# A change to a kernel

A Trainium2 kernel in raw Bass. Each change is traced through the code before it is run; then its result is given, and at the end why.

## The inputs

From the reference program:

~~~python
D_MODEL = 1024
BATCH = 1
SEQ = 512
DEPTH = 1
DEC_BATCH = 8
DEC_SEQ = 8
PAST_LEN = 4096
PAGE_SIZE = 128
N_META = 16
D_LRU = 1024
LRU_BLOCKS = 16
LRU_BW = D_LRU // LRU_BLOCKS
LRU_CONV = 4
LRU_C = 8.0
ML_HEADS = 4
D_ML = 1024
ML_DH = D_ML // ML_HEADS
MLSTM_CHUNK = 64
D_FF = 2816
FFN_CONV = 3
N_IN = D_LRU + 4 * D_ML + 2 * ML_HEADS + 2 * D_MODEL
EPS = 1e-6
kernel_name = "hawk_mlstm_parallel_gated_convffn_step"
~~~

The reference program's inputs, by name, type and shape:

~~~text
x_prompt: float32 [1, 512, 1024]
x_sample: float32 [8, 8, 1024]
state_lru_conv: float32 [1, 8, 3, 1024]
state_lru_h: float32 [1, 8, 1024]
state_mlstm_C: float32 [1, 8, 4, 256, 256]
state_mlstm_n: float32 [1, 8, 4, 256]
state_mlstm_m: float32 [1, 8, 4]
state_ffn_conv: float32 [1, 8, 2, 5632]
meta_tokens: float32 [16, 1024]
norm1_g: float32 [1, 1024]
w_in: float32 [1, 1024, 7176]
b_in: float32 [1, 7176]
lru_conv_w: float32 [1, 4, 1024]
lru_conv_b: float32 [1, 1024]
lru_w_r: float32 [1, 16, 64, 64]
lru_b_r: float32 [1, 1024]
lru_w_i: float32 [1, 16, 64, 64]
lru_b_i: float32 [1, 1024]
lru_lambda: float32 [1, 1024]
mlstm_head_g: float32 [1, 1024]
w_branch_a: float32 [1, 1024, 1024]
w_branch_b: float32 [1, 1024, 1024]
w_out: float32 [1, 1024, 1024]
norm2_g: float32 [1, 1024]
w_up: float32 [1, 1024, 5632]
ffn_conv_w: float32 [1, 3, 5632]
ffn_conv_b: float32 [1, 5632]
w_down: float32 [1, 2816, 1024]
final_g: float32 [1024]
~~~

## The kernel

This version passes the check below. Parts that the changes do not touch are left out, as marked.

~~~python
import numpy as np
import concourse.bass as bass
from concourse import mybir
from contextlib import ExitStack
F32 = mybir.dt.float32
F32R = mybir.dt.float32r
ALU = mybir.AluOpType
ACT = mybir.ActivationFunctionType
AX = mybir.AxisListType
ds = bass.ds
D = 1024
P = 128
KT = D // P
SEQ, META = 512, 16
TP = SEQ + META
NB, LS = 8, 8
T = TP + NB * LS
M0 = META - 2
HALF = M0 + 2 * P
BEGIN = 512 - HALF
HALF_D = T // 2
TD = T - META
TT = -(-T // P)
# ... lines 24 to 27 left out
LW, FW = 4, 3
FF = 2816
UPT = 2 * FF // P
HK = FF // P // 2
# ... lines 32 to 40 left out
COL_GA = COL_F + HEADS
COL_GB = COL_GA + D
C_N1, C_N2, C_BIN, C_BGA, C_BGB, C_CW, C_CB, C_BR, C_BI = 0, 8, 16, 56, 64, 72, 104, 112, 120
C_LAM, C_HG, C_H0 = 128, 136, 144
C_NS, C_FCB, C_FG = 256, 320, 364
# ... lines 46 to 48 left out
NROW = 15
COL_GROUPS = ((0, 8), (8, NROW))
ROWS = [128, 80, 116, 88, 44, 96, 96] + [88] * 8
B_GATE, B_U, B_GA, B_HEAD0, B_WA = 0, 1, 9, 17, 25
# ... lines 53 to 57 left out
B_HALF = 2 * HK + 8
B_END = B_FFN + 2 * B_HALF
# ... lines 60 to 67 stand in the diff
GATE_W = 32 + HEADS
def job(n):
    f, part = n % 8, n // 8
    return (f, 0, SPLIT) if part == 0 else (f, SPLIT, T)
PARTS = (1, 2, 0, 3)
TILES, T_NEXT = {}, T_HEAD0
for h_ in range(-1, HEADS):
    names = [("proj", h_ + 1, n_) for n_ in range(8)]
    for name_ in names:
        TILES[name_] = T_NEXT
        T_NEXT += 1
# ... lines 79 to 88 stand in the diff
UGR = LW - 1 + LS
UW = US + UGR * NB
UN = UW - (LW - 1)
UH = UN // 2
# ... lines 93 to 98 stand in the diff
TW = TT * P
PAIR = 2 * LS
# ... lines 101 to 113 left out
TB = 4 * T
SLOT = 4 * HK * P
WS = P + 16
# ... lines 117 to 122 left out
CV_N = SEQ + UG * NB
# ... lines 124 to 139 left out
        self.eng, self.sem, self.base, self.n = eng, sem, 0, 0
# ... lines 141 to 144 left out
    def wait(self):
        self.eng.wait_ge(self.sem, self.base + self.n)
# ... lines 147 to 166 left out
def hybrid_layer(nc, a, o):
    w_in, b_in = a["w_in"][0], a["b_in"][0]
    ctx = ExitStack()
    with ctx:
        base = 16512
        def sb(name, shape, off, dt=F32):
            return nc.alloc_sbuf_tensor_at(name, shape, dt, offset=base + off)
        def sem(name):
            return ctx.enter_context(nc.semaphore(name))
        o_a = 6 * SLOT
        o_c = o_a + 16 * TB + LINE
        o_b = o_c + 8 * TB
        o_h = o_b + 8 * TB
        o_p = o_h + 85568
        stage = sb("stage", [P, 2, HK * P], 0)
        whi = sb("whi", [P, 2, HK * P], 2 * SLOT, F32R)
        wlo = sb("wlo", [P, 2, HK * P], 4 * SLOT, F32R)
        def shifted(name, off):
            return sb(name, [P, 8 * T + 2], off, F32R)[:, 2:].rearrange("p (k t) -> p k t", t=T)
        def early(x, kk, t1):
            return bass.AP(x.tensor, x.offset + T * kk - 2, [x.ap[0], [1, t1 + 2]])
# ... lines 188 to 190 left out
        xh, xl = x_split[:, 0:8], x_split[:, 8:16]
        merged = sb("merged", [P, 8, T], o_c)
        hb = sb("hb", [P, 8, T], o_b)
        gs = sb("gate_scratch", [HEADS, 6, T], o_b)
        sq_tok = [sb(f"sq_tok{j}", [P, D], o_b + 4 * D * j) for j in range(2)]
# ... lines 196 to 204 stand in the diff
        def head_slot(name, shape, off):
            return [sb(f"{name}{s}", shape, o_h + SB * s + off) for s in range(2)]
# ... lines 207 to 265 left out
        pr = sb("product", [P, TD], o_c + 3 * TB + 8 * D)
        whi3 = sb("whi_third", [P, HK * P], o_p - 2 * SLOT - 64, F32R)
# ... lines 268 to 275 stand in the diff
        def gate_rows_of(ap, j):
            return bass.AP(ap.tensor, ap.offset + 32 * j, [ap.ap[0], [HEADS, 2], [1, HEADS]])
        def spaced(w):
            return w[:, 0:KT * WS].rearrange("p (k m) -> p k m", m=WS)[:, :, 0:P]
        def packed(ap):
            return ap.rearrange("p (k m) -> p k m", m=P)
# ... lines 282 to 289 left out
        cols = sb("cols", [P, NROW * P], o_p)
        r = o_p + 512 * NROW
        ident = sb("ident", [P, P], r)
        ones = sb("ones", [P, P], r + 512)
# ... lines 294 to 304 left out
        lam = [misc[:, 40 + 8 * n:48 + 8 * n] for n in range(6)]
# ... lines 306 to 319 left out
        ring = ctx.enter_context(nc.psum_tensor("ring", [P, 2, 2, 512], F32))
        bank = ctx.enter_context(nc.psum_tensor("bank", [P, 4, 512], F32))
        wide = [ring[:, s].rearrange("p h t -> p (h t)") for s in range(2)]
# ... lines 323 to 330 left out
        def bank2(s):
            return bank[:, 2 * s:2 * s + 2].rearrange("p h t -> p (h t)")
        def of(z, t0=0, t1=T):
            return z[:, BEGIN + t0:BEGIN + t1]
        def of_down(z, t0, t1=T):
# ... lines 336 to 341 stand in the diff
            return (m0, HALF), (HALF, T)
        def ffn_out(n):
# ... lines 344 to 349 left out
        w_loaded = [sem("w_loaded0"), sem("w_loaded1")]
        w_hi, w_lo = sem("w_hi"), sem("w_lo")
        tile_done, tile_evicted = sem("tile_done"), sem("tile_evicted")
        x_in = [sem(f"x_in{i}") for i in range(TT)]
# ... lines 354 to 362 stand in the diff
        lam_abs, lam_exp, gate_abs, gate_exp, gates_ready = (
            sem("lam_abs"), sem("lam_exp"), sem("gate_abs"), sem("gate_exp"), sem("gates_ready"))
# ... lines 365 to 411 left out
        def _(sp):
            def kview(w, kt_):
                return w.rearrange("(k p) m -> p k m", p=P)
            def load(b, slot, src, c0, k0=0, kn=KT):
                sp.dma_start(stage[:, slot, 0:kn * P].rearrange("p (k m) -> p k m", m=P),
                             src.rearrange("(k p) m -> p k m", p=P)[:, k0:k0 + kn, c0]
                             ).then_inc(w_loaded[slot], 16)
            def stream(b0, src, c0):
                def pair(i):
                    for j in range(2):
                        b = b0 + 2 * i + j
                        sp.wait_ge(w_lo, b - 1)
# ... lines 424 to 427 left out
            def load_tile(dst, sems, i):
                if i == 0:
                    sp.dma_start(dst[0:META, 0], meta).then_inc(sems[0], 16)
                    sp.dma_start(dst[META:P, 0], xp[0:P - META]).then_inc(sems[0], 16)
                elif i < TT - 1:
                    sp.dma_start(dst[:, i], xp[P * i - META:P * i - META + P]).then_inc(sems[i], 16)
# ... lines 434 to 444 stand in the diff
            load(2, 0, w_in, slice(P, 2 * P))
            sp.wait_ge(bd_zero, 1)
            for hf in range(2):
                lo_, hi_ = slice(BW * hf, BW * hf + BW), slice(BW - BW * hf, 2 * BW - BW * hf)
                wr, wi = (a[n][0].rearrange("(p two) c d -> two c p d", two=2)[hf] for n in ("lru_w_r", "lru_w_i"))
# ... lines 450 to 455 stand in the diff
                    (2, 64, aview(a["ffn_conv_b"][0])), (2, 108, aview(a["final_g"])),
                    (3, 0, a["ffn_conv_w"][0, 0:2].rearrange("j (f c) -> (j f) c", c=P)),
                    (4, 0, aview(a["ffn_conv_w"][0, 2])),
                    (5, 0, a["state_lru_conv"][0, 0:4].rearrange("b j (f c) -> (b j f) c", c=P)),
# ... lines 460 to 473 stand in the diff
                return D * (1 + part) + DH * h + P * j
            def main_load(g):
                b = B_U + g
                sp.wait_ge(w_lo, b - 1)
                if g < 16:
                    c0 = P * g if g < 8 else COL_GA + P * (g - 8)
                    load(b, b % 2, w_in, slice(c0, c0 + P))
                elif g < 24:
                    c0 = head_col(g - 16)
                    load(b, b % 2, w_in, slice(c0, c0 + P))
                else:
# ... lines 485 to 490 stand in the diff
                sp.dma_start(us[p % 2][BW:P, :], uc[0:BW, p]).then_inc(us_in[p % 2], 16)
# ... lines 492 to 521 left out
            def head_load(n):
                b = B_HEAD + n
                if n < 8 * HEADS:
                    c0 = head_col(n)
                else:
                    c0 = COL_GB + P * (n - 8 * HEADS)
# ... lines 528 to 688 left out
        def _(pool):
# ... lines 690 to 705 left out
            st.wait()
            for b in range(NB):
                c0 = 2 * PAIR * (b // 2) + PAIR + LS * (b % 2)
# ... lines 709 to 713 left out
            st.wait()
            for j in range(1, 4):
                st(pool.memset(mask[2 * PAIR * j:2 * PAIR * j + PAIR, 1, :], NEG))
            st.wait()
            def lo(b, slot, n):
                pool.wait_ge(w_hi, b)
                pool.tensor_tensor(spaced(wlo[:, slot]), packed(stage[:, slot, 0:n]), spaced(whi[:, slot]).bitcast(F32),
                                   ALU.subtract).then_inc(w_lo, 1)
            def los(b0, n, size):
# ... lines 723 to 750 stand in the diff
            st(pool.memset(vt[1][:, :, DH:VW], 1.0))
            st(pool.memset(q[0][:, :, 0:M0], 0.0))
            st.wait()
# ... lines 754 to 756 left out
            pool.wait_ge(w_lo, B_WB + 2)
            los(B_WB + 2, B_FFN - B_WB - 2, D)
            for i in range(2 * B_HALF):
                b = B_FFN + i
                w_, l_ = ffn_weight(i)
                pool.wait_ge(w_hi, b)
                if i % B_HALF < 2 * HK:
                    pool.tensor_tensor(spaced(l_), packed(stage[:, b % 2, 0:D]), spaced(w_).bitcast(F32), ALU.subtract
                                       ).then_inc(w_lo, 1)
                else:
                    pool.tensor_tensor(l_, stage[:, b % 2, :], w_.bitcast(F32), ALU.subtract).then_inc(w_lo, 1)
        @block.scalar
        def _(act):
            st = Chain(act, act_step)
            def hi(b, slot, n, t, loaded):
                act.wait_ge(w_loaded[slot], loaded)
                if t is not None:
                    act.wait_ge(tile_done, t)
                act.activation(spaced(whi[:, slot]), packed(stage[:, slot, 0:n]), ACT.Copy).then_inc(w_hi, 1)
            def loads_of(b):
                return 16 * ((b + 1) // 2)
# ... lines 778 to 791 left out
            for r0, src in ((72, a["lru_conv_w"][0].rearrange("j (f c) -> (j f) c", c=P)),
                            (104, aview(a["lru_conv_b"][0])), (112, aview(a["lru_b_r"][0])),
                            (120, aview(a["lru_b_i"][0]))):
                act.dma_start(rows[r0:r0 + src.shape[0], 0], src).then_inc(rows_in[0], 16)
            def square_tile(i):
                n = P if i < TT - 1 else LAST
                act.wait_ge(x_in[i], 32 if i in (0, TT - 1) else 16)
                if i:
                    st.wait()
                st(act.activation(sq_tok[0][0:n, :], x_tok[0:n, i], ACT.Square, accum_out=ss[0:n, i:i + 1]))
                st.wait()
            def rms_of(i):
                n = P if i < TT - 1 else LAST
                if i % 2:
                    act.wait_ge(x_sq, i // 2 + 1)
                act.activation(rms[0:n, i:i + 1], ss[0:n, i:i + 1], ACT.Sqrt, scale=1.0 / D,
                               bias=eps[0:n]).then_inc(rms_done, 1)
# ... lines 809 to 832 stand in the diff
            act.activation(cols[:, C_N1:C_N1 + 8], ring_bank(3)[:, 0:8], ACT.Copy).then_inc(tile_evicted, 1)
# ... lines 834 to 872 stand in the diff
                if p:
# ... lines 874 to 882 left out
                st.wait()
                st(act.activation(th[p % 2][:, :], rg[:, :], ACT.Tanh, scale=negc[:, p:p + 1]))
            def lru_decay(p):
                act.activation(u[:, p, 0:UN], rg[:, :], ACT.Exp, scale=negc[:, p:p + 1]).then_inc(lru_exp, 1)
            def lru_root(p):
                act.wait_ge(lru_q, p + 1)
                act.activation(th[p % 2][:, :], th[p % 2][:, :], ACT.Sqrt, scale=-1.0).then_inc(lru_sq, 1)
# ... lines 890 to 895 left out
            def lru_period(g):
                for p in range(8):
                    if LRU_EXP[p] == g:
                        lru_decay(p)
                if g == LRU_EXP[7]:
                    act.wait_ge(gate_abs, 1)
                    act.activation(gs[:, 2, :], gs[:, 2, :], ACT.Exp, scale=-1.0).then_inc(gate_exp, 1)
                for p in range(8):
                    if LRU_ROOT[p] == g:
                        lru_root(p)
                for p in range(8):
                    if LRU_TURN[p] == g:
                        lru_sigmoids(p)
                for p in range(8):
                    if LRU_SPLIT[p] == g:
# ... lines 911 to 917 stand in the diff
                act.wait_ge(tile_evicted, t)
                act.activation(u[:, g, US:UW].rearrange("p (b l) -> p b l", l=UGR)[:, :, LW - 1:],
                               of(z, TP).rearrange("p (b l) -> p b l", l=LS), ACT.Identity, bias=bias
# ... lines 921 to 927 left out
            def project(n):
                h, part, j = n // 8, PARTS[n % 8 // 2], n % 2
# ... lines 930 to 940 left out
                bias = cols[:, C_BIN + 8 * (part + 1) + 2 * h + j:][:, 0:1]
                if part == 1 + 1 and h >= 2:
                    act.wait_ge(c_out[6 + j], 16 * (h - 1))
                if part in (1, 2):
# ... lines 945 to 948 left out
                    act.activation(late_pairs(dst[:, j, N0:TW]), grouped(of(z, N0), PAIR),
                                   ACT.Identity, bias=bias).then_inc(tile_evicted, 1)
# ... lines 951 to 954 left out
            def spread(h):
# ... lines 956 to 958 left out
                for c in range(TT):
                    wc = wt[s][:, P * c:P * c + P]
                    act.activation(wc, wc, ACT.Exp, bias=gT[:, 4 * c + h:4 * c + h + 1]).then_inc(w_done, 1)
                act.wait_ge(eg_in[s], 16 * (h // 2 + 1))
                act.activation(ebcs[s][:, :], ebcs[s][:, :], ACT.Exp).then_inc(e_done, 1)
            def gate_evict():
                act.wait_ge(gate_rows_in, 48)
                act.wait_ge(gate_summed, 1)
# ... lines 967 to 976 stand in the diff
                if g < 8:
                    evict_u(g)
                elif g < 16:
                    f = g - 8
                    if f == 0:
                        act.wait_ge(x_spill, 16)
# ... lines 983 to 985 left out
                elif g == 24:
                    act.wait_ge(lc_done, 1)
                    st(act.activation(conv_out[:, :], bank2(0)[0:27, :], ACT.Copy))
                    act.activation(h_out[:, :], bank2(1)[0:72, 0:P], ACT.Copy).then_inc(lc_ready, 1)
            act.wait_ge(gt_done, 1)
            act.activation(guard, bank[:, 3, 0:4 * TT], ACT.Exp, scale=-1.0).then_inc(guard_ready, 1)
# ... lines 992 to 1139 left out
        def _(dve):
            st = Chain(dve, dve_step)
            stt, ts, tt, cpy = dve.scalar_tensor_tensor, dve.tensor_scalar, dve.tensor_tensor, dve.tensor_copy
            def mul_add(out, in0, scalar, in1, op0=ALU.mult, op1=ALU.add):
                return stt(out=out, in0=in0, scalar=scalar, in1=in1, op0=op0, op1=op1)
            def square_tile(i, count):
                n = P if i < TT - 1 else LAST
                dve.wait_ge(x_in[i], 16 if i < TT - 1 else 32)
                dve.wait_ge(const_done, 2)
                if count:
                    dve.wait_ge(x_sq, count)
                stt(out=sq_tok[1][0:n, :], in0=x_tok[0:n, i], scalar=1.0, in1=x_tok[0:n, i], op0=ALU.mult,
                    op1=ALU.mult, accum_out=ss[0:n, i:i + 1]).then_inc(x_sq, 1)
            def rms_diag(i, roots):
                n = P if i < TT - 1 else LAST
# ... lines 1155 to 1204 stand in the diff
                st.link(dve.reciprocal(z2, z))
                st.link(tt(z, y, z2, ALU.mult))
# ... lines 1207 to 1215 left out
            dve.wait_ge(tile_evicted, T_COLS2 + 1)
            st(ts(qb, cols[:, C_BIN + 8:C_BIN + 16], 1.0 / 16, None, ALU.mult))
            for g in range(2):
                hist = cols[:, C_LC[g]:C_LC[g] + 96].rearrange("p (b l f) -> p f b l", l=LW - 1, f=8)
                for b in range(4):
                    q0 = US + UGR * (4 * g + b)
# ... lines 1222 to 1231 stand in the diff
                st.link(ts(lam[4], L_, -1.0, 0.0, ALU.mult, ALU.max))
                st.link(tt(lam[4], lam[4], lam[1], ALU.add))
# ... lines 1234 to 1240 stand in the diff
                st(cpy(ulast[:, f, :].rearrange("p (n l) -> p n l", l=LW - 1),
                       u[:, f, US - UGR:UW].rearrange("p (n l) -> p n l", l=UGR)[:, :, LS:]))
                st.link(ts(uc[:, f], u[:, f, 0:UN], w[0], cols[:, C_CB + f:C_CB + f + 1], ALU.mult, ALU.add))
                for m in range(1, LW - 1):
                    st.link(mul_add(uc[:, f], u[:, f, m:m + UN], w[m], uc[:, f]))
                mul_add(uc[:, f], u[:, f, LW - 1:UW], w[LW - 1], uc[:, f]).then_inc(conv_done, 1)
# ... lines 1247 to 1317 left out
            def gates_inter():
                A, M = yy, s4
# ... lines 1320 to 1677 left out
        def _(pe):
            def begin(t):
                if not isinstance(t, int) or t >= 2:
                    pe.wait_ge(tile_evicted, t - 1)
            def split_product(z, slot, kn, xh_, xl_, wait_k=None, ks=None, weight=None, m0=0):
                wh, wl = weight or (whi[:, slot], wlo[:, slot])
                for kk in ks or range(kn):
                    if wait_k:
                        wait_k(kk)
                    for m, (w, x) in enumerate(((wh, xh_), (wh, xl_), (wl, xh_))):
                        for t0, t1 in halves(m0):
                            x_ = x[:, kk, t0:t1] if t0 else early(x, kk, t1)
# ... lines 1690 to 1701 stand in the diff
            pe.transpose(ring_bank(3)[:, 0:8], rows[0:8, 0, :], ident[0:8, 0:8]).then_inc(tile_done, 1)
            def keep_clock(count):
# ... lines 1704 to 1712 stand in the diff
                f, t0, t1 = job(n)
                for i in tiles:
                    m = P if i < TT - 1 else LAST
                    pe.wait_ge(x_in[i], 32 if i in (0, TT - 1) else 16)
# ... lines 1717 to 1733 stand in the diff
                        last = pe.matmul(bank[32 * j:32 * j + 32, 2 + hf, 0:T // 2], gate_w[:, kk, :],
                                         x_raw[:, kk, T // 2 * hf:T // 2 * hf + T // 2], start=kk < 4, stop=kk >= 4,
                                         tile_position=(0, 32 * j), skip_group_check=True)
                last.then_inc(gate_psum, 1)
            def gate_sums():
                pe.wait_ge(gate_sel_ready, 1)
                pe.wait_ge(gate_scaled, 1)
                for hf in range(2):
# ... lines 1742 to 1750 stand in the diff
                    pe.wait_ge(tile_evicted, T_COLS + 1)
                turn(n, [0])
            for n in range(4):
                turn(n, [1]).then_inc(tile_done, 1)
            def rms_rows(part):
# ... lines 1756 to 1768 stand in the diff
                turn(n, tiles).then_inc(tile_done, 1)
            def late_turn(n):
# ... lines 1771 to 1800 stand in the diff
                if p:
# ... lines 1802 to 1808 stand in the diff
                        for hf in range(2):
                            last = pe.matmul(bank[:, 2 * g + hf, 0:UH], bd[g][:, p, :], uc[:, p, UH * hf:UH * hf + UH],
# ... lines 1811 to 1814 left out
                A, B = slice(0, BW), slice(BW, P)
                for hf in range(2):
                    c_ = slice(UH * hf, UH * hf + UH)
                    for g, k_, m_ in ((0, A, A), (0, B, B), (1, A, B), (1, B, A)):
                        x_ = us[p % 2][k_, c_] if g else uc[k_, p, c_]
# ... lines 1820 to 1832 stand in the diff
                    pe.wait_ge(w_lo, b + 1)
# ... lines 1834 to 1837 left out
                m0 = 0 if h < HEADS and PARTS[n // 2] in (1, 2) else M0
                last = split_product(wide[proj_slot(h, n)], b % 2, KT, xh, xl, ks=ks, m0=m0)
                if ks[-1] == KT - 1:
                    last.then_inc(tile_done, 1)
# ... lines 1842 to 2101 left out
~~~

## The check

Each version is built for the chip and then run in the instruction-level simulator with its race detector on. The run must end, and the outputs must be finite and agree with the reference within bounds. A version can fail by a data race, a semaphore race, a deadlock, NaN or inf, wrong values, a read of memory that it has not written, or a refusal by the build. The simulator fills memory that was never written with NaN and refuses most reads of bytes that still belong to an earlier tile. The race detector takes semaphore waits and drains, with what follows from them, as order. Queue order serves between TensorE's matmuls and transposes, except in the row-tile case below; on another engine it does not order a compute instruction's write after an earlier compute instruction's read, whatever the distance. It also counts as data races, when nothing orders them, two engines on one PSUM bank and 32-partition quadrant, reads included; two matmuls from different row tiles of one tiling mode into one bank and quadrant; and two Pool instructions in which different Q7 cores both read or both write the same 16 partitions, the cores being counted from each operand's start partition. A wait on an engine's compute instruction covers its earlier compute instructions. Most reads of SBUF or PSUM bytes last written under another tensor's name are refused, padding included.

## Change 1, to the kernel above

~~~diff
--- before.py
+++ after.py
@@ -60,8 +60,10 @@
 T_COLS = 0
 T_XN = 1
 XN = 16
-T_COLS2 = T_XN + XN
-T_U = T_COLS2 + 2
+RAW = 3
+T_RAW = T_XN + XN
+T_COLS2 = T_RAW + 2
+T_U = T_COLS2
 T_GA = T_U + 8
 T_HEAD0 = T_GA + 8
 SPLIT = 2 * P
@@ -79,10 +81,10 @@
     if h_ < 0:
         T_WA = T_NEXT
         T_NEXT += 8
-LRU_TURN = (3, 6, 9, 11, 13, 15, 17, 19)
-LRU_EXP = (4, 7, 10, 12, 14, 16, 18, 20)
-LRU_ROOT = (5, 8, 12, 14, 16, 18, 21, 21)
-LRU_SPLIT = (6, 9, 13, 15, 17, 19, 22, 23)
+LRU_TURN = (5, 7, 9, 11, 13, 15, 17, 19)
+LRU_EXP = (6, 8, 10, 12, 14, 16, 18, 20)
+LRU_ROOT = (8, 10, 12, 14, 16, 18, 21, 21)
+LRU_SPLIT = (9, 11, 13, 15, 17, 19, 22, 23)
 LRU_SWAP = (0, 6, 7, 9, 12, 14, 16, 18)
 U0 = LW - 1
 US = U0 + TP
@@ -93,6 +95,8 @@
 def proj_slot(h, n):
     return TILES["proj", h, n] % 2 if h else (T_HEAD0 + n) % 2
 def main_tile(g):
+    if g < 2:
+        return T_RAW + g
     if g < 16:
         return T_U + g
     return TILES["proj", 0, g - 16] if g < 24 else T_WA + g - 24
@@ -196,9 +200,9 @@
         resid = sb("resid", [P, 8, T], o_b)
         x_raw = sb("x_raw", [P, 8, T], o_c)
         diag = [sb(f"rms_diag{i}", [P, P], o_b + 8 * D + 512 * i) for i in range(TT)]
-        xn_full = [sb(f"xn_full{i}", [P, T - SPLIT], o_b + 8 * D + 512 * TT + 4 * (T - SPLIT) * i) for i in range(6)]
-        assert 8 * D + 512 * TT + 24 * (T - SPLIT) <= 8 * TB
+        assert 8 * D + 512 * TT <= 8 * TB
         x_tok = sb("x_tok", [P, TT, D], o_h)
+        xn = sb("xn", [P, 8, T], o_h)
         rrow = sb("rms_row", [P, T], o_h + 4 * D * TT)
         SB = 6 * TB + 10272 + 384
         assert 4 * D * TT + TB <= SB
@@ -268,8 +272,8 @@
         wlo3 = sb("wlo_third", [P, HK * P], o_p - SLOT - 64, F32R)
         assert r + 72 * UPT <= o_p - 2 * SLOT - 64
         gate_in_w = stage[:, 0, D + 296:D + 296 + 8 * KT].rearrange("p (k c) -> p k c", c=8)
-        gate_w = sb("gate_w", [P, KT, 32], o_p - 2 * SLOT - 64)
-        gate_sel = sb("gate_sel", [P, GATE_W], o_p - SLOT - 64)
+        gate_w = sb("gate_w", [P, KT, 32], o_b + 8 * D + 512 * TT)
+        gate_sel = sb("gate_sel", [P, GATE_W], o_b + 8 * D + 512 * TT + 128 * KT)
         gate_z = sb("gate_z", [P, T], o_b + 7 * TB)
         def by_halves(ap):
             return ap.rearrange("p (h t) -> p h t", h=2)
@@ -336,6 +340,10 @@
             return z[:, 512 - HALF_D + t0:512 - HALF_D + t1]
         def of_first(z, t0=0, t1=T):
             return z[:, SPLIT + t0:SPLIT + t1]
+        def z_raw(g):
+            return bank2(g)[:, SPLIT - BEGIN:] if g < 2 else wide[(T_U + g) % 2]
+        def spread_bank(part):
+            return ring[:, (T_U + 3) % 2, part]
         def ring_bank(n):
             return ring[:, n % 4 // 2, n % 2]
         def halves(m0):
@@ -354,9 +362,11 @@
         rows_in = [sem("rows_in0"), sem("rows_in1")]
         gate_rows_in, x2_in = sem("gate_in"), sem("x2_in")
         const_done, xn_hi = sem("const_done"), sem("xn_hi")
-        n1_in, gate_w_in, raw_done, diag_done, rb_psum, rb_ready, xn_lo, xn_lo_b, x_spill = (
-            sem("n1_in"), sem("gate_w_in"), sem("raw_done"), sem("diag_done"), sem("rb_psum"), sem("rb_ready"),
+        n1_in, gate_w_in, diag_done, rb_psum, rb_ready, xn_lo, xn_lo_b, x_spill = (
+            sem("n1_in"), sem("gate_w_in"), sem("diag_done"), sem("rb_psum"), sem("rb_ready"),
             sem("xn_lo"), sem("xn_lo_b"), sem("x_spill"))
+        xr_hi, xr_lo, xr_scaled, xn_scaled, x_used, u_ready = (
+            sem("xr_hi"), sem("xr_lo"), sem("xr_scaled"), sem("xn_scaled"), sem("x_used"), sem("u_ready"))
         rms_done, x_sq = sem("rms_done"), sem("x_sq")
         gate_sel_ready, gate_psum, gate_scaled, gate_summed, gate_evicted = (
             sem("gate_sel_ready"), sem("gate_psum"), sem("gate_scaled"), sem("gate_summed"), sem("gate_evicted"))
@@ -434,11 +444,13 @@
                 else:
                     sp.dma_start(dst[0:TAIL, i], xp[SEQ - TAIL:SEQ]).then_inc(sems[i], 16)
                     sp.dma_start(dst[TAIL:LAST, i], xs).then_inc(sems[i], 16)
-            for i in range(TT):
+            for i in range(2):
+                load_tile(x_tok, x_in, i)
+            load(1, 1, w_in, slice(0, P))
+            for i in range(2, TT):
                 load_tile(x_tok, x_in, i)
             sp.dma_start(gate_in_w, w_in.rearrange("(k p) m -> p k m", p=P)[:, :, COL_I:COL_I + 2 * HEADS]
                          ).then_inc(gate_w_in, 16)
-            load(1, 1, w_in, slice(0, P))
             def params(arrived, group):
                 for rtile, r0, src in group:
                     sp.dma_start(rows[r0:r0 + src.shape[0], rtile], src).then_inc(arrived, 16)
@@ -450,6 +462,8 @@
                 sp.dma_start(bd[0][lo_, :, lo_], wr).then_inc(bd_in, 16)
                 sp.dma_start(bd[1][lo_, 0:1, lo_], wi[:, 0:1]).then_inc(bd_in, 16)
                 sp.dma_start(bd[1][hi_, 1:8, lo_], wi[:, 1:8]).then_inc(bd_in, 16)
+            sp.wait_ge(w_lo, 1)
+            load(3, 1, w_in, slice(2 * P, 3 * P))
             params(rows_in[1], ((1, 0, aview(a["lru_lambda"][0])), (1, 8, aview(a["mlstm_head_g"][0])),
                     (1, 16, a["state_lru_h"][0].rearrange("b (f c) -> (b f) c", c=P)),
                     (2, 0, a["state_mlstm_n"][0].rearrange("b h (i c) -> (b h i) c", c=P)),
@@ -460,14 +474,12 @@
                     (6, 0, a["state_lru_conv"][0, 4:8].rearrange("b j (f c) -> (b j f) c", c=P))))
             sp.dma_start(rows[0:2 * UPT, 7:7 + NB],
                          a["state_ffn_conv"][0].rearrange("b j (f c) -> (j f) b c", c=P)).then_inc(rows_in[1], 16)
-            sp.wait_ge(w_lo, 2)
-            load(3, 1, w_in, slice(2 * P, 3 * P))
             sp.wait_ge(const_done, 2)
             sp.dma_start(gbias[:, 0:1], b_in[COL_I:COL_F].rearrange("(h o) -> h o", o=1)).then_inc(gate_rows_in, 16)
             sp.dma_start(gbias[:, 1:2], b_in[COL_F:COL_GA].rearrange("(h o) -> h o", o=1)).then_inc(gate_rows_in, 16)
             with nc.allow_non_contiguous_dma(reason="32 single values"):
                 sp.dma_start(mst, a["state_mlstm_m"][0].rearrange("b h -> h b")).then_inc(gate_rows_in, 16)
-            sp.wait_ge(raw_done, XN)
+            sp.wait_ge(tile_evicted, T_XN + XN)
             sp.dma_start(xdram, flat(x_raw[:, :, :])).then_inc(x_spill, 16)
             def head_col(n):
                 h, part, j = n // 8, PARTS[n % 8 // 2], n % 2
@@ -485,6 +497,8 @@
                     load(b, b % 2, a["w_branch_a"][0], slice(P * (g - 24), P * (g - 24) + P))
             def swap_halves(p):
                 sp.wait_ge(conv_done, p + 1)
+                if p <= 1:
+                    sp.wait_ge(xn_lo, 2)
                 if p >= 3:
                     sp.wait_ge(lru_ps, p - 1)
                 sp.dma_start(us[p % 2][0:BW, :], uc[BW:P, p]).then_inc(us_in[p % 2], 16)
@@ -723,28 +737,30 @@
                 with pool.Fori(0, n // 2) as i:
                     for j in range(2):
                         lo(b0 + 2 * i + j, (b0 + j) % 2, size)
-            def xn_low(n):
-                f, t0, t1 = job(n)
-                pool.wait_ge(xn_hi, n + 1)
-                pool.tensor_tensor(xl[:, f, t0:t1], xn_full[n % 6][:, 0:t1 - t0], xh[:, f, t0:t1].bitcast(F32),
-                                   ALU.subtract).then_inc(xn_lo, 1)
-            xn_low(0)
-            xn_low(1)
+            lo(1, 1, D)
             pool.wait_ge(gate_w_in, 16)
             pool.wait_ge(tile_evicted, T_COLS + 1)
             pool.tensor_tensor(gate_w[:, :, 0:2 * HEADS], gate_in_w,
                                cols[:, C_N1:C_N1 + KT].rearrange("p (k o) -> p k o", o=1).to_broadcast([P, KT, 2 * HEADS]),
                                ALU.mult).then_inc(w_lo, 1)
-            for n in range(2, 8):
-                xn_low(n)
             sel_ = gate_sel[:, :]
             sel = bass.AP(sel_.tensor, sel_.offset, [sel_.ap[0], [32, 2], [1, HEADS]])
             st.link(pool.tensor_tensor(sel, gate_rows_of(ident[:, :], 0), gate_rows_of(ident[:, :], 1), ALU.add))
             st.link(pool.tensor_tensor(sel, sel, gate_rows_of(ident[:, :], 2), ALU.add))
             pool.tensor_tensor(sel, sel, gate_rows_of(ident[:, :], 3), ALU.add).then_inc(gate_sel_ready, 1)
-            pool.wait_ge(w_lo, 2)
             lo(2, 0, D)
-            los(3, B_WA + 5, D)
+            pool.wait_ge(w_hi, 3)
+            pool.tensor_tensor(spaced(wlo3), packed(stage[:, 1, 0:D]), spaced(whi3).bitcast(F32), ALU.subtract
+                               ).then_inc(w_lo, 1)
+            pool.wait_ge(tile_evicted, T_XN + XN)
+            pool.wait_ge(rb_ready, 2)
+            for f in range(5, 8):
+                pool.tensor_tensor(xn[:, f], x_raw[:, f], rrow[:, :], ALU.mult).then_inc(xr_scaled, 1)
+            lo(4, 0, D)
+            for f in range(2):
+                pool.wait_ge(xn_hi, f + 1)
+                pool.tensor_tensor(xl[:, f], xn[:, f], xh[:, f].bitcast(F32), ALU.subtract).then_inc(xn_lo, 1)
+            los(5, B_WA + 3, D)
             pool.wait_ge(lru_h, 8)
             pool.wait_ge(lru_ps, 8)
             st(pool.memset(vt[0][:, :, DH:VW], 1.0))
@@ -809,24 +825,47 @@
             def raw_copy(n):
                 f, t0, t1 = job(n)
                 act.wait_ge(tile_done, T_XN + n + 1)
-                act.activation(x_raw[:, f, t0:t1], ring_bank(n)[:, 0:t1 - t0], ACT.Copy).then_inc(raw_done, 1)
+                act.wait_ge(tile_evicted, T_XN + n)
+                act.activation(x_raw[:, f, t0:t1], ring_bank(n)[:, 0:t1 - t0], ACT.Copy).then_inc(tile_evicted, 1)
             def row_copy(part):
                 t0, t1 = (0, SPLIT) if part == 0 else (SPLIT, T)
                 act.wait_ge(rb_psum, part + 1)
-                act.activation(rrow[:, t0:t1], bank[:, 3 - part, 0:t1 - t0], ACT.Copy).then_inc(rb_ready, 1)
-            def xn_high(n):
+                act.activation(rrow[:, t0:t1], spread_bank(part)[:, 0:t1 - t0], ACT.Copy).then_inc(rb_ready, 1)
+            def raw_high(n):
                 f, t0, t1 = job(n)
                 act.wait_ge(tile_evicted, T_XN + n + 1)
-                act.activation(xh[:, f, t0:t1], xn_full[n % 6][:, 0:t1 - t0], ACT.Copy).then_inc(xn_hi, 1)
-            def columns(t, m0, m1):
+                act.activation(xh[:, f, t0:t1], x_raw[:, f, t0:t1], ACT.Copy, scale=cols[:, C_N1 + f:C_N1 + f + 1]
+                               ).then_inc(xr_hi, 1)
+            def xn_high(f):
+                if f < 6:
+                    act.wait_ge(x_used, f + 2)
+                else:
+                    act.wait_ge(tile_done, T_U + 3)
+                if f < 5:
+                    act.wait_ge(xn_scaled, f + 1)
+                    act.activation(xh[:, f], xn[:, f], ACT.Copy).then_inc(xn_hi, 1)
+                else:
+                    act.wait_ge(xr_scaled, f - 4)
+                    act.activation(xh[:, f], xn[:, f], ACT.Copy, scale=cols[:, C_N1 + f:C_N1 + f + 1]).then_inc(xn_hi, 1)
+            def columns(n, z):
+                t, (m0, m1) = T_COLS2 + n, COL_GROUPS[n]
+                act.wait_ge(tile_evicted, t)
                 act.wait_ge(tile_done, t + 1)
                 for m in range(m0, m1):
-                    ins = act.activation(cols[:, P * m:P * m + ROWS[m]],
-                                         wide[t % 2][:, P * (m - m0):P * (m - m0) + ROWS[m]], ACT.Copy)
+                    c0 = 0 if m else C_N2
+                    ins = act.activation(cols[:, P * m + c0:P * m + ROWS[m]],
+                                         z[:, P * (m - m0) + c0:P * (m - m0) + ROWS[m]], ACT.Copy)
                     if m < m1 - 1:
                         st(ins)
                     else:
                         ins.then_inc(tile_evicted, 1)
+            def add_bias(g):
+                bias = cols[:, C_BIN + g:C_BIN + g + 1]
+                act.wait_ge(tile_evicted, (T_RAW if g < 2 else T_U) + g + 1)
+                prompt = u[:, g, U0:US]
+                sample = u[:, g, US:UW].rearrange("p (b l) -> p b l", l=UGR)[:, :, LW - 1:]
+                st(act.activation(prompt, prompt, ACT.Identity, bias=bias))
+                act.activation(sample, sample, ACT.Identity, bias=bias).then_inc(u_ready, 1)
             square_tile(0)
             rms_of(0)
             act.wait_ge(tile_done, T_COLS + 1)
@@ -834,39 +873,27 @@
             for n in range(4):
                 raw_copy(n)
             rms_of(1)
+            hi(1, 1, D, None, 16)
+            for n in range(8):
+                raw_high(n)
+            square_tile(2)
+            for n in range(8, 12):
+                raw_copy(n)
+            raw_high(8)
+            raw_high(9)
+            hi(2, 0, D, None, loads_of(2))
+            for n in range(10, XN):
+                raw_high(n)
+            act.wait_ge(w_loaded[1], loads_of(3))
+            act.activation(spaced(whi3), packed(stage[:, 1, 0:D]), ACT.Copy).then_inc(w_hi, 1)
+            square_tile(4)
+            for i in range(2, TT):
+                rms_of(i)
             row_copy(0)
-            square_tile(2)
-            rms_of(2)
-            for n in range(2):
-                xn_high(n)
-                raw_copy(n + 4)
-            square_tile(4)
-            rms_of(4)
-            rms_of(3)
-            for n in (2, 3):
-                xn_high(n)
-                raw_copy(n + 4)
-            hi(1, 1, D, None, 16)
             row_copy(1)
-            xn_high(4)
-            xn_high(5)
-            raw_copy(8)
-            raw_copy(9)
-            xn_high(6)
-            xn_high(7)
-            raw_copy(10)
-            raw_copy(11)
-            for n in range(8, 12):
-                xn_high(n)
-                raw_copy(n + 4)
-            for n in range(12, XN):
-                xn_high(n)
-            hi(2, 0, D, None, loads_of(2))
-            for n in range(2):
-                act.wait_ge(tile_evicted, T_COLS2 + n)
-                columns(T_COLS2 + n, *COL_GROUPS[n])
-            act.wait_ge(lam_abs, 1)
-            act.activation(lam[0], lam[0], ACT.Exp, scale=-1.0).then_inc(lam_exp, 1)
+            hi(4, 0, D, T_RAW + 2, loads_of(4))
+            columns(0, wide[(T_U + 3) % 2])
+            columns(1, bank2(0))
             def hu(ap):
                 return ap.rearrange("p (h t) -> p h t", h=2)
             def lru_sigmoids(p):
@@ -911,7 +938,7 @@
                         lru_split(p)
             def evict_u(g):
                 t = T_U + g
-                z = bank2(0)[:, SPLIT - BEGIN:] if g == 0 else wide[t % 2]
+                z = wide[t % 2]
                 bias = cols[:, C_BIN + g:C_BIN + g + 1]
                 act.wait_ge(tile_done, t + 1)
                 st(act.activation(u[:, g, U0:US], of(z, 0, TP), ACT.Identity, bias=bias))
@@ -967,10 +994,18 @@
                 st(act.activation(by_halves(gs[:, 0, :]), bank[0:HEADS, 2:4, 0:T // 2], ACT.Identity, bias=gbias[:, 0:1]))
                 act.activation(by_halves(gs[:, 1, :]), bank[32:32 + HEADS, 2:4, 0:T // 2], ACT.Copy
                                ).then_inc(gate_evicted, 1)
-            for g in range(31):
-                if g:
-                    lru_period(g)
-                if g == 2:
+            for f in range(4):
+                xn_high(f)
+            hi(5, 1, D, T_RAW + 1, loads_of(5))
+            for f in range(4, 8):
+                xn_high(f)
+            act.wait_ge(lam_abs, 1)
+            act.activation(lam[0], lam[0], ACT.Exp, scale=-1.0).then_inc(lam_exp, 1)
+            for g in range(RAW):
+                add_bias(g)
+            for g in range(RAW, 31):
+                lru_period(g)
+                if g == 4:
                     gate_evict()
                 main_hi(g)
                 t = main_tile(g)
@@ -1155,50 +1190,67 @@
                 dve.wait_ge(rms_done, roots)
                 st.link(dve.reciprocal(rms[0:n, i:i + 1], rms[0:n, i:i + 1]))
                 ts(diag[i][0:n, 0:n], ident[0:n, 0:n], rms[0:n, i:i + 1], None, ALU.mult).then_inc(diag_done, 1)
-            def xn_scaled(n):
+            def raw_copy(n):
                 f, t0, t1 = job(n)
-                dve.wait_ge(rb_ready, n // 8 + 1)
-                dve.wait_ge(raw_done, n + 1)
-                if 6 <= n < 14:
-                    dve.wait_ge(xn_lo, n - 5)
-                elif n >= 14:
-                    dve.wait_ge(xn_lo_b, n - 13)
-                mul_add(xn_full[n % 6][:, 0:t1 - t0], ring_bank(n)[:, 0:t1 - t0], cols[:, C_N1 + f:C_N1 + f + 1],
-                        rrow[:, t0:t1], ALU.mult, ALU.mult).then_inc(tile_evicted, 1)
-            def xn_low(n):
+                dve.wait_ge(tile_done, T_XN + n + 1)
+                dve.wait_ge(tile_evicted, T_XN + n)
+                cpy(x_raw[:, f, t0:t1], ring_bank(n)[:, 0:t1 - t0]).then_inc(tile_evicted, 1)
+            def raw_low(n):
                 f, t0, t1 = job(n)
-                dve.wait_ge(xn_hi, n + 1)
-                tt(xl[:, f, t0:t1], xn_full[n % 6][:, 0:t1 - t0], xh[:, f, t0:t1].bitcast(F32), ALU.subtract
-                   ).then_inc(xn_lo_b, 1)
+                dve.wait_ge(xr_hi, n + 1)
+                mul_add(xl[:, f, t0:t1], x_raw[:, f, t0:t1], cols[:, C_N1 + f:C_N1 + f + 1], xh[:, f, t0:t1].bitcast(F32),
+                        ALU.mult, ALU.subtract).then_inc(xr_lo, 1)
+            def u_scaled(g):
+                t = (T_RAW if g < 2 else T_U) + g
+                z = z_raw(g)
+                dve.wait_ge(tile_done, t + 1)
+                dve.wait_ge(tile_evicted, t)
+                st(tt(u[:, g, U0:US], of(z, 0, TP), rrow[:, 0:TP], ALU.mult))
+                st.wait()
+                tt(u[:, g, US:UW].rearrange("p (b l) -> p b l", l=UGR)[:, :, LW - 1:],
+                   of(z, TP).rearrange("p (b l) -> p b l", l=LS), rrow[:, TP:T].rearrange("p (b l) -> p b l", l=LS),
+                   ALU.mult).then_inc(tile_evicted, 1)
+            def xn_low(f):
+                dve.wait_ge(xn_hi, f + 1)
+                if f < 5:
+                    tt(xl[:, f], xn[:, f], xh[:, f].bitcast(F32), ALU.subtract).then_inc(xn_lo_b, 1)
+                else:
+                    mul_add(xl[:, f], xn[:, f], cols[:, C_N1 + f:C_N1 + f + 1], xh[:, f].bitcast(F32),
+                            ALU.mult, ALU.subtract).then_inc(xn_lo_b, 1)
             st.link(dve.memset(bd[0][:, :, :], 0.0))
             dve.memset(bd[1][:, :, :], 0.0).then_inc(bd_zero, 1)
             dve.wait_ge(const_done, 2)
             rms_diag(0, 1)
             square_tile(1, 0)
+            for n in range(4, 8):
+                raw_copy(n)
             rms_diag(1, 2)
-            dve.wait_ge(tile_evicted, T_XN)
-            for n in range(4):
-                xn_scaled(n)
+            for n in range(8):
+                raw_low(n)
             square_tile(3, 1)
-            rms_diag(2, 3)
-            rms_diag(3, 5)
-            rms_diag(4, 5)
-            for n in range(4, 8):
-                xn_scaled(n)
-            dve.wait_ge(w_hi, 1)
-            dve.wait_ge(w_lo, 1)
-            tt(spaced(wlo[:, 1]), packed(stage[:, 1, 0:D]), spaced(whi[:, 1]).bitcast(F32), ALU.subtract).then_inc(w_lo, 1)
-            xn_scaled(8)
-            xn_scaled(9)
-            xn_low(8)
-            xn_scaled(10)
-            xn_low(9)
-            xn_scaled(11)
-            for n in range(10, 14):
-                xn_low(n)
-                xn_scaled(n + 2)
-            for n in (14, 15):
-                xn_low(n)
+            for n in range(12, XN):
+                raw_copy(n)
+                if n > 13:
+                    raw_low(n - 6)
+            for n in range(10, XN):
+                raw_low(n)
+            for i in range(2, TT):
+                rms_diag(i, i + 1)
+            dve.wait_ge(rb_ready, 2)
+            u_scaled(0)
+            u_scaled(1)
+            for f in range(5):
+                mul_add(xn[:, f], x_raw[:, f], cols[:, C_N1 + f:C_N1 + f + 1], rrow[:, :], ALU.mult, ALU.mult
+                        ).then_inc(xn_scaled, 1)
+            u_scaled(2)
+            dve.wait_ge(tile_evicted, T_COLS2 + 2)
+            mul_add(lam[0], cols[:, C_LAM:C_LAM + 8], -1.0, cols[:, C_LAM:C_LAM + 8], ALU.mult, ALU.max).then_inc(lam_abs, 1)
+            xn_low(2)
+            xn_low(3)
+            dve.wait_ge(gate_psum, 1)
+            tt(by_halves(gate_z[:, :]), bank[:, 2:4, 0:T // 2], by_halves(rrow[:, :]), ALU.mult).then_inc(gate_scaled, 1)
+            for f in range(4, 8):
+                xn_low(f)
             st(dve.memset(u[:, :, 0:LW - 1], 0.0))
             def log1p_first(y, z, z2, p):
                 st.link(ts(z, y, 2.0, None, ALU.add))
@@ -1222,10 +1274,6 @@
                     st(cpy(u[:, :, q0:q0 + LW - 1], hist[:, :, b, :]))
             def lru_rates():
                 L_ = cols[:, C_LAM:C_LAM + 8]
-                mul_add(lam[0], L_, -1.0, L_, ALU.mult, ALU.max).then_inc(lam_abs, 1)
-                dve.wait_ge(gate_psum, 1)
-                dve.wait_ge(rb_ready, 2)
-                tt(by_halves(gate_z[:, :]), bank[:, 2:4, 0:T // 2], by_halves(rrow[:, :]), ALU.mult).then_inc(gate_scaled, 1)
                 dve.wait_ge(lam_exp, 1)
                 log1p_first(*lam[0:4])
                 log1p_rest(*lam[0:4])
@@ -1234,7 +1282,10 @@
                 ts(negc, lam[4], -LRU_C, None, ALU.mult).then_inc(negc_ready, 1)
                 st(cpy(nst[:, 1:NS, :], cols[:, C_NS:C_NS + 64].rearrange("p (b n) -> p b n", n=8)))
             def conv(f):
-                dve.wait_ge(tile_evicted, T_U + 1 + f)
+                if f < RAW:
+                    dve.wait_ge(u_ready, f + 1)
+                else:
+                    dve.wait_ge(tile_evicted, T_U + 1 + f)
                 if f == 0:
                     st.wait()
                 w = [cols[:, C_CW + 8 * m + f:C_CW + 8 * m + f + 1] for m in range(LW)]
@@ -1690,12 +1741,9 @@
                             last = pe.matmul(of(z, t0 or -2, t1), w[:, kk * WS:kk * WS + P], x_,
                                              start=kk == 0 and m == 0, stop=kk == kn - 1 and m == 2)
                 return last
-            def gemm(b, t, bslot, tslot, kn, xh_, xl_, wait_k=None, m0=M0, free=None):
+            def gemm(b, t, bslot, tslot, kn, xh_, xl_, wait_k=None, m0=M0):
                 pe.wait_ge(w_lo, b + 1)
-                if free is None:
-                    begin(t)
-                else:
-                    pe.wait_ge(tile_evicted, free)
+                begin(t)
                 split_product(wide[tslot], bslot, kn, xh_, xl_, wait_k, m0=m0).then_inc(tile_done, 1)
             pe.wait_ge(const_done, 2)
             pe.wait_ge(n1_in, 16)
@@ -1704,9 +1752,9 @@
                 for _ in range(count):
                     pe.transpose(bank[:, 0, 0:P], ident[:, :], ident[:, :])
             keep_clock(10)
-            def row_transposes(t, m0, m1):
+            def row_transposes(z, m0, m1):
                 for m in range(m0, m1):
-                    last = pe.transpose(wide[t % 2][:, P * (m - m0):P * (m - m0) + ROWS[m]],
+                    last = pe.transpose(z[:, P * (m - m0):P * (m - m0) + ROWS[m]],
                                         rows[0:ROWS[m], m, :], ident[0:ROWS[m], 0:ROWS[m]])
                 last.then_inc(tile_done, 1)
             def turn(n, tiles):
@@ -1717,17 +1765,18 @@
                     last = pe.transpose(ring_bank(n)[:, P * i - t0:P * i - t0 + m], x_tok[0:m, i, P * f:P * f + P],
                                         ident[0:m, 0:m])
                 return last
-            def part_step(z, M, step, wh, wl, kk, part):
-                f, t0, t1 = job(8 * part + kk)
-                pe.wait_ge(xn_lo_b if part else xn_lo, kk + 1)
-                for m, (w, x) in enumerate(((wh, xh), (wh, xl), (wl, xh))):
-                    last = pe.matmul(of_first(z, t0, t1)[0:M], w[:, step * kk:step * kk + M], x[:, f, t0:t1],
+            def raw_step(g, part, kk):
+                n = 8 * part + kk
+                f, t0, t1 = job(n)
+                slot = (B_U + g) % 2
+                pe.wait_ge(w_lo, 3 if g else 1)
+                pe.wait_ge(xr_lo, n + 1)
+                for m, (w, x) in enumerate(((whi, xh), (whi, xl), (wlo, xh))):
+                    last = pe.matmul(of_first(bank2(g), t0, t1), w[:, slot, WS * kk:WS * kk + P], x[:, f, t0:t1],
                                      start=kk == 0 and m == 0, stop=kk == KT - 1 and m == 2)
                 return last
             def gate_products():
-                pe.wait_ge(w_lo, 1)
-                pe.wait_ge(raw_done, XN)
-                pe.wait_ge(rb_ready, 2)
+                pe.wait_ge(tile_evicted, T_RAW + 2)
                 for hf in range(2):
                     for kk in range(KT):
                         j = kk % 4
@@ -1742,9 +1791,6 @@
                     last = pe.matmul(bank[0:GATE_W, 2 + hf, 0:T // 2], gate_sel[:, :],
                                      gate_z[:, T // 2 * hf:T // 2 * hf + T // 2], start=True, stop=True)
                 last.then_inc(gate_summed, 1)
-            def first_step(part, kk):
-                pe.wait_ge(w_lo, 2)
-                return part_step(bank2(0), P, WS, whi[:, 1], wlo[:, 1], kk, part)
             for n in range(4):
                 if n == 3:
                     keep_clock(4)
@@ -1756,13 +1802,10 @@
                 tiles = range(2) if part == 0 else range(2, TT)
                 for i in tiles:
                     m = P if i < TT - 1 else LAST
-                    if i == 1:
-                        keep_clock(5)
                     pe.wait_ge(diag_done, i + 1)
-                    last = pe.matmul(bank[:, 3 - part, P * (i - tiles[0]):P * (i - tiles[0]) + m], ones[0:m, :],
+                    last = pe.matmul(spread_bank(part)[:, P * (i - tiles[0]):P * (i - tiles[0]) + m], ones[0:m, :],
                                      diag[i][0:m, 0:m], start=i == tiles[0], stop=True, skip_group_check=True)
                 last.then_inc(rb_psum, 1)
-            rms_rows(0)
             keep_clock(6)
             def next_turn(n, tiles):
                 pe.wait_ge(tile_evicted, T_XN + n - 3)
@@ -1771,30 +1814,41 @@
                 next_turn(n, range(2, TT))
             for n in range(4, 8):
                 next_turn(n, range(2))
-            keep_clock(10)
-            rms_rows(1)
+            keep_clock(12)
+            for kk in range(4):
+                raw_step(0, 0, kk)
             for n in range(8, 12):
                 late_turn(n)
-            first_step(0, 0)
-            first_step(0, 1)
-            late_turn(12)
-            first_step(0, 2)
-            first_step(0, 3)
-            late_turn(13)
-            first_step(0, 4)
-            first_step(0, 5)
-            late_turn(14)
-            first_step(0, 6)
-            first_step(0, 7)
-            late_turn(15)
-            for kk in range(7):
-                first_step(1, kk)
-            pe.wait_ge(rows_in[0], 16 * 7)
-            pe.wait_ge(rows_in[1], 16 * 11)
-            pe.wait_ge(tile_evicted, T_COLS2)
-            for n in range(2):
-                row_transposes(T_COLS2 + n, *COL_GROUPS[n])
-            first_step(1, 7).then_inc(tile_done, 1)
+            for kk in range(4, 8):
+                raw_step(0, 0, kk)
+            for n in range(12, 16):
+                late_turn(n)
+            for kk in range(4):
+                raw_step(0, 1, kk)
+            for kk in range(4):
+                raw_step(1, 0, 2 * kk)
+                raw_step(1, 0, 2 * kk + 1)
+                last = raw_step(0, 1, 4 + kk)
+            last.then_inc(tile_done, 1)
+            for kk in range(8):
+                last = raw_step(1, 1, kk)
+            last.then_inc(tile_done, 1)
+            pe.wait_ge(w_lo, 4)
+            pe.wait_ge(tile_evicted, T_XN + XN)
+            for kk in range(KT):
+                last = split_product(wide[(T_U + 2) % 2], None, KT, xh, xl, ks=[kk], weight=(whi3[:, :], wlo3[:, :]), m0=0)
+                last.then_inc(x_used if kk < KT - 1 else tile_done, 1)
+                if kk == 0:
+                    rms_rows(0)
+                    rms_rows(1)
+                elif kk == 4:
+                    pe.wait_ge(rows_in[0], 16 * 7)
+                    pe.wait_ge(rows_in[1], 16 * 11)
+                    pe.wait_ge(rb_ready, 2)
+                    row_transposes(wide[(T_U + 3) % 2], *COL_GROUPS[0])
+                elif kk == 6:
+                    pe.wait_ge(tile_evicted, T_RAW + 1)
+                    row_transposes(bank2(0), *COL_GROUPS[1])
             gate_products()
             def lru_gates(p):
                 pe.wait_ge(conv_done, p + 1)
@@ -1802,7 +1856,7 @@
                     pe.wait_ge(lru_sig, p)
                 else:
                     pe.wait_ge(bd_in, 96)
-                    pe.wait_ge(tile_evicted, T_U + 1)
+                    pe.wait_ge(tile_evicted, T_COLS2 + 2)
                     pe.wait_ge(gate_evicted, 1)
                 if p == 0:
                     for g in range(2):
@@ -1820,13 +1874,18 @@
                         last = pe.matmul(bank[m_, 2 * g + hf, 0:UH], bd[g][k_, p, m_], x_, start=True, stop=True,
                                          tile_position=(k_.start, m_.start), skip_group_check=True)
                 last.then_inc(lru_ps, 1)
-            for g in range(1, 16):
+            def xn_split(kk):
+                if kk < 2:
+                    pe.wait_ge(xn_lo, kk + 1)
+                else:
+                    pe.wait_ge(xn_lo_b, kk - 1)
+            for g in range(RAW, 16):
                 if g in LRU_TURN:
                     lru_gates(LRU_TURN.index(g))
-                elif g == 2:
+                elif g == 4:
                     gate_sums()
-                gemm(B_U + g, T_U + g, (B_U + g) % 2, (T_U + g) % 2, KT, xh, xl, m0=0 if g < 8 else M0,
-                     free=T_COLS2 + 2 if g == 1 else None)
+                gemm(B_U + g, T_U + g, (B_U + g) % 2, (T_U + g) % 2, KT, xh, xl, xn_split if g == RAW else None,
+                     m0=0 if g < 8 else M0)
             def fill(h, n, ks=range(KT)):
                 b, t = (B_HEAD if h else B_HEAD0) + 8 * h + n, TILES["proj", h, n]
                 if ks[0] == 0:
~~~

### Trace

1. Inventory, in diff order.
- Constants: `RAW`, `T_RAW`, `T_COLS2`, `T_U` and the LRU tables are renumbered. `main_tile` gets a raw case.
- SBUF: `xn_full` goes; `xn` [P,8,T] is added at `o_h`; `gate_w` and `gate_sel` move to `o_b`.
- PSUM: `z_raw` and `spread_bank` are added. Semaphores: `raw_done` goes; `xr_hi`, `xr_lo`, `xr_scaled`, `xn_scaled`, `x_used`, `u_ready` are added.
- SP: loads are reordered, the spill waits on `tile_evicted`, and `swap_halves` waits on `xn_lo`.
- Pool: weight remainders use `wlo3`; `xn` rows 5-7 are scaled; `xl` rows 0-1 are formed.
- ACT: raw copies, raw high parts, `xn_high`, `columns`, `add_bias`.
- DVE: raw copies, raw low parts, `u_scaled`, `xn` rows 0-4, `xl` rows 2-7; `gate_z` moves earlier.
- PE: u0 and u1 come from raw x in `bank`, u2 from raw x with `whi3`, and g=3 onward from the rescaled x, with `xn_split`.

2. Tile numbers. T_XN=1, T_RAW=17, T_COLS2=T_U=19. PE completes: columns 1, sixteen turns up to 17, u0 18, u1 19, column groups 20 and 21, u2 22. `main_tile(2)` is 21, so its completion count is 22. `T_U` equalling `T_COLS2` is harmless, since u0 and u1 do not use `T_U`.

3. Can `tile_evicted` be met by different increments? `raw_copy(n)` waits `T_XN + n` on both engines: n=0 waits 1, n=4 (DVE) waits 5, n=15 waits 16 and brings 17. `u_scaled(0)` waits 17, `u_scaled(1)` 18, `columns` 19 and 20, `u_scaled(2)` 21. Every increment is ordered by a wait on the previous count. This closes.

4. Deadlock around the row statistics. DVE waits `rb_ready` 2; ACT `row_copy` waits `rb_psum`; PE issues `rms_rows` after kk=0 of u2, needing `diag_done` 5. DVE does `rms_diag(2..4)` before its `rb_ready` wait. PE also needs `w_lo` 4: lo(1) gives 1, `gate_w` 2, lo(2) 3, `wlo3` 4, and Pool reaches these without `rb_ready`. `columns(1)` needs transposes at kk=6, which wait `T_RAW + 1`=18, from `u_scaled(0)`. No cycle.

5. The raw low parts. The order is n=0..7, then 8 and 9 inside the copy loop (n=14, 15), then 10..15, so `xr_lo` counts match `n + 1`. PE turn 12 needs raw steps 0..7, hence `xr_lo` 8, which DVE gives before copying 12. Good.

6. PSUM banks. u0 uses `bank` 0-1, u1 uses 2-3. `(T_U+2)%2`=1, so u2 is in ring half 1; the spread and the first columns use half 0. PE waited for 17 evictions before u2, and for `rb_ready` 2 before the columns overwrite the spread. Second columns go into `bank` 0-1 after eviction 18; `gate_products` uses banks 2-3 after 19 evictions (it waits `T_RAW + 2`=19). These accesses are ordered.

7. `xn` over `x_tok`. TB=2368, so `xn` takes 18944 bytes, below `rrow` at 20480. Last readers are the turns (before eviction 17), and the squares, all before the diagonals that lead to `rb_ready` 2. Both writers wait on that. Closed. `gate_w` ends at 8192+2560+1024=11776 within `o_b`, clear of `sq_tok` and `diag`; its memset is left out. `whi3` spans 8*144=1152 of 1408 elements; early neighbours there are in left-out lines.

8. Overwriting raw x in `xh`. `early` starts at `x.offset + T * kk - 2`, so step kk also reads the last two elements of row kk-1. `xn_high(f)` waits `x_used` f+2, meaning step f+1 is done: f=0 waits 2, f=5 waits 7 (the maximum is 7), f=6,7 wait `tile_done` 22. The write after raw reads is ordered. The low writes follow `xn_hi`.

9. Does the same two-element reach hurt the new reads at g=3? `xn_split(kk)` waits only for row kk. For kk=1..7 the previous row was awaited by the preceding step. For kk=0 and x=`xh` the two elements are the pad before the buffer. For kk=0 and x=`xl`: `xh, xl = x_split[:, 0:8], x_split[:, 8:16]`, so `xl.offset - 2` is `xh[:, 7, 590:592]`. At g=3, m0=0, the first part has t0=0 and takes the `early` branch. So the first step of g=3 reads the end of `xh` row 7.

10. Who writes those bytes, and what orders it? ACT's `xn_high(7)` writes all of `xh[:, 7]`, waiting `tile_done` 22 and `xr_scaled` 3. PE before kk=0 of g=3 waits `w_lo` 5, `tile_evicted` 21 and `xn_lo` 1. Count 5 of `w_lo` comes from Pool's lo(4), behind hi(4), which ACT issues before the columns; eviction 21 is `columns(1)`; `xn_lo` 1 follows `xn_high(0)`. All of these precede `xn_high(7)` on ACT. `lru_gates` first appears at g=5 and `gate_sums` at g=4, so no other wait intervenes. In the other direction, `xn_high(7)` waits for u2, not for g=3.

11. Could the value be unimportant? The two columns land at BEGIN-2 and are not used by `of`, so the result is unaffected, yet the bytes are read by PE while ACT may write them. The removed schedule had every `xh` piece finished through `part_step` before the first `early` read. Only rows 188-190, which define `x_split`, are left out; the visible slices with row length T, and `LINE` bytes of padding after 16 rows, fit an adjacent layout.

12. Remaining places. `add_bias` waits the matching evictions 18, 19, 22, and conv waits `u_ready`. `swap_halves` waits `xn_lo` 2, while DVE's own reads precede `conv_done`. The load of slot 1 waits `w_lo` 1, after both readers. `columns` skips the first eight columns already read by others.

13. Weighing: counts, banks and the wait graph hold. The one open access is the `xl` kk=0 read of `xh[:, 7]`'s tail at g=3 against `xn_high(7)`, unordered on every schedule. The forecast is a data race between PE and ACT in SBUF.

Verdict before the run: it fails with a data race (chance of passing: 17 in 100).

### Result

The version failed with a data race.

~~~text
RaceCondition: Single-core race (core 0)
READ(x_split_52) without proper synchronization with prior op WRITE(x_split_52) which is Activation instruction #72, but this READ is only synchronized with Activation instructions through #64.
Prior Instruction I-1254 : ACT Activation wait:S[xr_scaled]>=3 out=[dt.float32r@x_split_52_set+4146:[[9474, 128], [1, 592]]] in=[dt.float32@xn_66_set+4144:[[4736, 128], [1, 592]], 0, dt.float32@cols_134_set+7:[[1920, 128], [1, 1]], 0] func=ActivationFunctionType.Copy  update:S[xn_hi]++1
Current Instruction I-4858 :  PE Matmult out=[dt.float32@ring_set+240:[[2048, 128], [1, 272]]] in=[dt.float32r@x_split_52_set+4736:[[9474, 128], [1, 272]], dt.float32r@whi_50_set:[[2816, 128], [1, 128]]] start_tensor_calc=False stop_tensor_calc=False tile_size=(128, 128) tile_position=(0, 0) 
~~~

## Trying a fix

Steps 9 and 10 found it: `xn_high(7)` (instruction #72) writes elements 4146 to 4737 of `x_split`, and the PE read starts at 4736, ordered only through #64. The repair must put all eight `xn_hi` increments before kk=0 of g=3; `xn_split` already holds that step's waits.

~~~diff
--- before.py
+++ after.py
@@ -1876,4 +1876,6 @@
                 last.then_inc(lru_ps, 1)
             def xn_split(kk):
+                if kk == 0:
+                    pe.wait_ge(xn_hi, 8)
                 if kk < 2:
                     pe.wait_ge(xn_lo, kk + 1)
~~~

`xn_hi` rises only in `xn_high`, eight times, so count 8 covers the write of row 7. `xn_high(7)` needs u2 (`tile_done` 22), `xr_scaled` 3 and the load behind `hi(5)`, none of which waits on g=3, so no cycle appears. u2's own first read of that tail follows `xr_lo` 16. The remaining risk is a second fault in overlapping buffers whose lines are left out, which the early stop may have hidden. Chance of passing: 77 in 100.

The patched version passed the check.

The run confirms that waiting for `xn_hi` 8 before step 0 removes the race, and no second fault showed; the patched version was not run on a chip. It cures the fault for the check. It gives up an overlap: every step of g=3 now follows all eight rows of `xh`, although row 7 is first needed for the result at step 7. The try's "must" says too much: only the product of step 0 that reads `xl` needs the order, and an operand without the two leading elements would not touch row 7 of `xh` at all. The row-by-row waits on `xl` stay. No other printed place needs the wait.

## Why change 1 failed

The rule, from the check's text and the message, is that a read and a write of the same bytes on two engines need an order between them, from waits or drains and what follows from them, whether or not the values read are used. `xn_split(0)` covers only row 0, while the operand from `early` also takes in a neighbour's elements.

Before the change, `part_step` waited for every piece of `xh` before the first `early` read. Tiles after g=3 need no wait of their own, because step 7 of g=3 waits `xn_lo_b` 6, behind `xn_hi` 8.

On a chip. Only the checker objects to this; by the code and the pages no harm to the result on a chip follows (not run).

The trace in hindsight. The forecast was right. Steps 9 and 10 decided it: the reach from `xl` row 0 into `xh[:, 7, 590:592]`, and waits that end at `xn_high(0)`. Step 11 inferred the layout of `x_split`, whose definition is in left-out lines; the message settles it, since its row of 9474 is two elements plus 16 rows of 592. Step 7 left the neighbours of `whi3` and the memset of `gate_w` to left-out lines. The patched version keeps both and passes.

To carry over. When a change replaces a wait for the whole operand by waits row by row, compute the first and last element of each access pattern, and check that the waits before it also cover another engine's writes to any element of a neighbouring row or half.
